# A change to a kernel

A Trainium2 kernel in raw Bass. Each change is traced through the code before it is run; then its result is given, and at the end why.

## The inputs

From the reference program:

~~~python
D_MODEL = 1024
BATCH = 1
SEQ = 512
DEPTH = 1
HEAD_DIM = 64
A_GROUPS = ((128, 1), (512, 4), (2048, 16))
A_HEADS = 4
B_Q_HEADS = 8
B_KV_HEADS = 2
B_GROUP = B_Q_HEADS // B_KV_HEADS
B_WINDOW = 128
C_HEADS = 4
X_HEADS = 4
MEM_LEN = 256
D_FF = -(-8 * D_MODEL // (3 * 256)) * 256
NUM_BUCKETS = 32
MAX_DISTANCE = 2048
BLOCK = 128
N_A_BIAS = len(A_GROUPS) * A_HEADS
N_BIAS_HEADS = N_A_BIAS + B_Q_HEADS
FGATE_BIAS = 3.0
NEG_INF = -1e30
LN_EPS = 1e-5
ALPHA = (2 * DEPTH) ** 0.25
BETA = (8 * DEPTH) ** -0.25
IN_SPLITS = (
    len(A_GROUPS) * A_HEADS * HEAD_DIM,
    len(A_GROUPS) * A_HEADS * HEAD_DIM,
    len(A_GROUPS) * A_HEADS * HEAD_DIM,
    B_Q_HEADS * HEAD_DIM,
    B_KV_HEADS * HEAD_DIM,
    B_KV_HEADS * HEAD_DIM,
    C_HEADS * HEAD_DIM,
    C_HEADS * HEAD_DIM,
    C_HEADS * HEAD_DIM,
    C_HEADS,
    3 * D_MODEL,
)
IN_WIDTH = sum(IN_SPLITS)
SPLIT_POINTS = [int(p) for p in np.cumsum(IN_SPLITS)[:-1]]
~~~

The reference program's inputs, by name, type and shape:

~~~text
x: float32 [1, 512, 1024]
mem: float32 [1, 256, 1024]
w_in: float32 [1, 1024, 6916]
b_in: float32 [1, 6916]
attn_sinks: float32 [1, 8]
w_branch_a: float32 [1, 256, 1024]
w_branch_b: float32 [1, 512, 1024]
w_branch_c: float32 [1, 256, 1024]
w_mix_out: float32 [1, 1024, 1024]
ln1_g: float32 [1, 1024]
ln1_b: float32 [1, 1024]
w_xq: float32 [1, 1024, 256]
w_xkv: float32 [1, 1024, 512]
w_xo: float32 [1, 256, 1024]
ln2_g: float32 [1, 1024]
ln2_b: float32 [1, 1024]
w_ffn_in: float32 [1, 1024, 5632]
w_ffn_out: float32 [1, 2816, 1024]
ln3_g: float32 [1, 1024]
ln3_b: float32 [1, 1024]
rel_bias: float32 [32, 20]
~~~

## The kernel

This version passes the check below. Parts that the changes do not touch are left out, as marked.

~~~python
from contextlib import ExitStack
import numpy as np
import concourse.bass as bass
from concourse import mybir
from concourse.alu_op_type import AluOpType as ALU
F32 = mybir.dt.float32
F32R = mybir.dt.float32r
BF16 = mybir.dt.bfloat16
ACT = mybir.ActivationFunctionType
P = 128
D = 1024
SEQ = 512
MEM = 256
DH = 64
KT = D // P
TT = SEQ // P
N_AH, N_G = 4, 3
N_BH, N_BKV, N_CH, N_XH = 8, 2, 4, 4
D_FF = 2816
N_BIAS = N_G * N_AH + N_BH
# ... lines 21 to 23 left out
SCALE = DH ** -0.5
# ... lines 25 to 32 left out
VBC_N = 128 + 256 + 4
# ... lines 34 to 42 left out
def table_constants():
    d1 = 2 * P - 1 - np.arange(SEG1)
    d4 = P - 1 - np.arange(SEG4)
    dist = np.concatenate([d1, 4 * d4, 4 * d4])
    bucket = t5_bucket(np.maximum(dist, 0))
    one_hot = (np.arange(N_BUCKETS)[:, None] == bucket[None]).astype(np.float32)
    a1 = np.where((d1 >= 0) & (d1 <= 128), 0.0, MASK)
    b1 = np.where((d1 >= 0) & (d1 <= 127), 0.0, MASK)
    a4 = np.where(d4 >= 0, 0.0, MASK)
    a16 = np.where((d4 >= 0) & (d4 % 4 == 0), 0.0, MASK)
    heads = [np.concatenate([b1 if h >= N_G * N_AH else a1, a4, a16]) for h in range(N_BIAS)]
    return one_hot, np.stack(heads).astype(np.float32)
# ... lines 55 to 60 stand in the diff
PVBC = 18
PQB = 22
PG = 31
PM = 63
PKX = 71
PVX = 73
PXQ = 75
PXO = 77
PF = 79
PO = PF + 2 * (D_FF // P)
P_END = PO + D_FF // P
# ... lines 72 to 80 left out
N_SELF = 12
# ... lines 82 to 87 left out
def make_jobs():
    jobs = []
    for h in range(N_AH):
# ... lines 91 to 118 left out
def make_cross_jobs():
    jobs = []
    for h in range(N_XH):
# ... lines 122 to 125 left out
def side_work(jobs):
    side = []
    for j in range(N_SELF):
# ... lines 129 to 131 left out
        if 4 <= k < N_SELF:
            items = ([("base", k, 0)] if k >= 8 else []) + [("bank", k, b) for b in range(len(jobs[k][0]))]
            for i, item in enumerate(items):
# ... lines 135 to 137 left out
def build_layer(nc, A, out):
    JOBS = make_jobs() + make_cross_jobs()
    SIDE = side_work(JOBS)
    N_JOB = len(JOBS)
    units_before, groups_before = [0], [0]
    for banks, groups in JOBS:
        units_before.append(units_before[-1] + sum(map(len, banks)))
        groups_before.append(groups_before[-1] + len(groups))
    bank_list = [(j, b) for j, (banks, _) in enumerate(JOBS) for b in range(len(banks))]
    bank_index = {jb: n for n, jb in enumerate(bank_list)}
    bank_units_end = {}
    n = 0
    for j, b in bank_list:
        n += len(JOBS[j][0][b])
        bank_units_end[(j, b)] = n
    group_list = [(j, g) for j, (_, groups) in enumerate(JOBS) for g in range(len(groups))]
    group_index = {jg: n for n, jg in enumerate(group_list)}
    acc_end, acc_of, acc_kind = [], {}, []
    for n, (j, g) in enumerate(group_list):
        grp = JOBS[j][1][g]
# ... lines 158 to 163 left out
    N_ACC = len(acc_end)
    acc_by_dve = [k == "A1" for k, _ in acc_kind]
    acc_count = []
    c_act = c_dve = 0
    for by_dve in acc_by_dve:
        c_dve += by_dve
        c_act += not by_dve
        acc_count.append(c_dve if by_dve else c_act)
    accs_after = {j: [m for m in range(N_ACC) if group_list[acc_end[m]][0] == j] for j in range(N_JOB)}
# ... lines 173 to 181 left out
    rows1 = nc.dram_tensor("rows1", (N_AH + N_BH, P, SEG1), F32, kind="Internal")
    rows4 = nc.dram_tensor("rows4", (N_AH, P, SEG4), F32, kind="Internal")
    rows16 = nc.dram_tensor("rows16", (N_AH, P, SEG16), F32, kind="Internal")
    with ExitStack() as ctx:
        def sem(name):
            return ctx.enter_context(nc.semaphore(name))
        def sb(name, shape, dt=F32, stack=None):
            return (stack or ctx).enter_context(nc.sbuf_tensor(name, shape, dt))
# ... lines 190 to 192 left out
        xt_hi = sb("xt_hi", [P, KT, SEQ], F32R)
        xt_lo = sb("xt_lo", [P, KT, SEQ], F32R)
# ... lines 195 to 202 left out
        stat_a = sb("stat_a", [P, TT, N_G, 2, N_AH])
        stat_nat = sb("stat_nat", [P, TT, N_G, 2, N_AH])
        parts = sb("parts", [P, 3, TT * N_G * 2 * N_AH], BF16)
        rest = sb("rest", [P, TT * N_G * 2 * N_AH])
        moved = sb("moved", [P, TT * 2 * 24])
        comb_min = sb("comb_min", [P, TT, N_AH])
        comb_e = sb("comb_e", [P, TT, N_G, N_AH])
        comb_z = sb("comb_z", [P, TT, N_G, N_AH])
        factor = sb("factor", [P, TT, N_G, N_AH])
        factor_s = sb("factor_s", [P, 2, TT, N_AH])
# ... lines 213 to 221 left out
        ncum_t = sb("ncum_t", [N_CH, SEQ])
# ... lines 223 to 226 left out
        with ExitStack() as st:
            memt_hi = sb("memt_hi", [P, KT, MEM], F32R, st)
            memt_lo = sb("memt_lo", [P, KT, MEM], F32R, st)
        sa = sb("sa", [P, 2, 512])
        ht = sb("ht", [P, 512])
        sb("hold_mem", [P, 2 * KT * MEM - 3 * 512])
        with ExitStack() as st:
            qk = sb("qk", [P, T_N, SEQ], F32, st)
            va = sb("va", [P, TT, 768], F32, st)
            vbc = sb("vbc", [P, TT, VBC_N], F32, st)
            tab1 = sb("tab1", [P, N_AH + N_BH, 256], F32, st)
            tab4 = sb("tab4", [P, N_AH, P], F32, st)
            tab16 = sb("tab16", [P, N_AH, P], F32, st)
            prob = sb("prob", [P, 4, 2048], F32, st)
            pt = sb("pt", [P, PT_SLOTS, 512], F32, st)
        with ExitStack() as st:
            sb("hold_qk", [P, T_N * SEQ + TT * 768 + TT * VBC_N], F32, st)
            mem_nat = sb("mem_nat", [P, 2, D], F32, st)
            sb("hold_tab", [P, (N_AH + N_BH) * 256 - 2 * D + 2 * N_AH * P], F32, st)
            x_nat = sb("x_nat", [P, TT, D], F32, st)
            one_hot = sb("one_hot", [N_BUCKETS, SEG_N], F32, st)
            seg_mask = sb("seg_mask", [N_BIAS, SEG_N], F32, st)
            seg_row = sb("seg_row", [N_BIAS, SEG_N], F32, st)
            b_rows = sb("b_rows", [54, P], F32, st)
# ... lines 251 to 256 stand in the diff
            with ExitStack() as st:
                sg = sb("sg", [P, 6, 512], F32, st)
                mt = sb("mt", [P, 3, 512], F32, st)
# ... lines 260 to 272 stand in the diff
                ox_hi = sb("ox_hi", [P, 2, SEQ], F32R, st)
                ox_lo = sb("ox_lo", [P, 2, SEQ], F32R, st)
            with ExitStack() as st:
                h_hi = sb("h_hi", [P, FF_T, SEQ], F32R, st)
                h_lo = sb("h_lo", [P, FF_T, SEQ], F32R, st)
        ps = ctx.enter_context(nc.psum_tensor("ps", [P, 8, 512], F32))
        raw_in = [sem(f"raw_in{i}") for i in range(2)]
        hi_done, lo_done, piece_done = sem("hi_done"), sem("lo_done"), sem("piece_done")
        x_in = [sem(f"x_in{t}") for t in range(TT)]
        mem_in, small_in, resid_in = sem("mem_in"), sem("small_in"), sem("resid_in")
        const_ready = sem("const_ready")
# ... lines 284 to 286 left out
        proj_out = sem("proj_out")
        score_ps, ncum_ps, base_ready, diag_ready = sem("score_ps"), sem("ncum_ps"), sem("base_ready"), sem("diag_ready")
        neg_ready, exp_done, rsum_ready = sem("neg_ready"), sem("exp_done"), sem("rsum_ready")
        prob_dve, prob_pool = sem("prob_dve"), sem("prob_pool")
        esink_done = sem("esink_done")
        pt_ps, pt_act, pt_dve, av_done = sem("pt_ps"), sem("pt_act"), sem("pt_dve"), sem("av_done")
        acc_act, acc_dve = sem("acc_act"), sem("acc_dve")
# ... lines 294 to 297 left out
        fparts_ready, back_ps, factor_ready = sem("fparts_ready"), sem("back_ps"), sem("factor_ready")
        abs_ready, act_f, lparts_ready, cum_ps, cum_ready, cumt_ps, cumt_out = (
            sem("abs_ready"), sem("act_f"), sem("lparts_ready"), sem("cum_ps"), sem("cum_ready"), sem("cumt_ps"), sem("cumt_out"))
        o_hi_done, o_lo_done = sem("o_hi_done"), sem("o_lo_done")
# ... lines 302 to 312 left out
        POOL_SCALES = (1, 3)
        def scale_units(j):
            for banks in JOBS[j][0]:
                for kind, h, t, _, cols, at in banks:
                    if kind == "A0":
                        f = factor[:, t, 0, h:h + 1]
                    elif kind in ("A1", "A2"):
                        f = factor_s[:, 0 if kind == "A1" else 1, t, h:h + 1]
                    else:
                        n = stat_col(kind, h, t)
                        f = rsum[:, n:n + 1]
# ... lines 324 to 329 stand in the diff
            hi, lo = w_hi[p % 2], w_lo[p % 2]
            i, slot = piece_place(p)
            r = raw[slot]
            if p == PQB + 4:
                return r[:, 0:1024], hi[:, 0:1024], lo[:, 0:1024]
            if PVBC <= p < PQB:
                n = 2 * VBC_N
                return r[:, i * n:(i + 1) * n], hi[:, 0:n], lo[:, 0:n]
            if is_tile_piece(p):
                v = r[:, :].rearrange("p (k c) -> p k c", k=KT)[:, :, i * P:(i + 1) * P]
                return v, hi[:, :].rearrange("p (k c) -> p k c", k=KT), lo[:, :].rearrange("p (k c) -> p k c", k=KT)
# ... lines 341 to 351 left out
        def chunk_loads(c):
            r = raw[c % 2]
            k8 = r[:, :].rearrange("p (k c) -> p k c", k=KT)
# ... lines 355 to 363 left out
            if p < PQB:
                k0 = 4 * (c - 9)
                v = r[:, 0:4 * VBC_N].rearrange("p (k c) -> p k c", k=4)
                return [(v[:, :, 0:128], w_in[:, k0:k0 + 4, VB0:VB0 + 128]),
                        (v[:, :, 128:VBC_N], w_in[:, k0:k0 + 4, VC0:VC0 + 260])]
# ... lines 369 to 371 left out
            if c == 13:
                return [(r[:, 0:1024].rearrange("p (k c) -> p k c", k=KT), w_in[:, :, KB:KB + 128])]
# ... lines 374 to 396 left out
        def _(sp):
            sp.dma_start(x_nat[:, 0, :], A["x"][0, 0:P, :]).then_inc(x_in[0], 16)
            sp.dma_start(raw[0][:, :].rearrange("p (k c) -> p k c", k=KT), chunk_loads(0)[0][1]).then_inc(raw_in[0], 16)
# ... lines 400 to 410 left out
            for i in range(N_PAIR):
                for q in range(4):
                    sp.wait_ge(lo_done, i * 8 + (PG + 2 * q - 2))
                    k8 = raw[q % 2][:, :].rearrange("p (k c) -> p k c", k=KT)
# ... lines 415 to 420 left out
            for c in range(CM, CF):
                load(c)
                if c == CM:
                    sp.wait_ge(o_lo_done, KT)
                    sp.dma_start(resid[:, :, :], A["x"][0].rearrange("(t p) n -> p t n", p=P)).then_inc(resid_in, 16)
                    for i, w in enumerate(("ln1_g", "ln1_b")):
                        sp.dma_start(gb[:, i, :], A[w][0:1, :].to_broadcast([P, D])).then_inc(gb_in, 16)
            sp.wait_ge(gb_done, 2 * TT)
            for i, w in enumerate(("ln2_g", "ln2_b")):
                sp.dma_start(gb[:, i, :], A[w][0:1, :].to_broadcast([P, D])).then_inc(gb_in, 16)
            for i in range(FF_PAIR):
                for q in range(2):
                    sp.wait_ge(lo_done, i * 4 + (PF + 2 * q - 2))
                    n0 = i * 256 + q * D_FF
                    sp.dma_start(raw[q][:, :].rearrange("p (k c) -> p k c", k=KT),
                                 w_f1[:, :, n0:n0 + 256]).then_inc(raw_in[q], 16)
            sp.wait_ge(gb_done, 4 * TT)
            for i, w in enumerate(("ln3_g", "ln3_b")):
# ... lines 439 to 448 left out
        def _(pool):
# ... lines 450 to 473 left out
            copies = ((rows1, 0, 0, N_AH, 0, SEG1), (rows1, N_AH, N_G * N_AH, N_BH, 0, SEG1),
                      (rows4, 0, N_AH, N_AH, SEG1, SEG4), (rows16, 0, 2 * N_AH, N_AH, SEG1 + SEG4, SEG16))
# ... lines 476 to 480 left out
            for tab, rows, nh, width, cols in ((tab1, rows1, N_AH + N_BH, SEG1, 256), (tab4, rows4, N_AH, SEG4, P),
                                               (tab16, rows16, N_AH, SEG16, P)):
                for h in range(nh):
                    pool.dma_start(tab[:, h, :], bass.AP(rows, h * P * width + P - 1, [[width - 1, P], [1, cols]])).then_inc(table_in, 16)
            def scale_probs(j):
                for v, f in scale_units(j):
                    pool.tensor_scalar(v, v, f, None, ALU.mult).then_inc(prob_pool, 1)
            def mask_diagonals(j):
                for kind, h, t, _, cols, at in sorted(sum(JOBS[j][0], []), key=lambda u: u[2]):
# ... lines 490 to 492 left out
            pool.wait_ge(factor_ready, 2)
            for j in POOL_SCALES:
                scale_probs(j)
            for j in range(8, N_SELF):
# ... lines 497 to 523 left out
        def _(act):
            def split(p):
# ... lines 526 to 530 left out
                act.copy(hi, src).then_inc(hi_done, 1)
            def turn_drain(n, count):
                t, hf = n // 2, n % 2
                act.wait_ge(turned, count + 1)
                act.copy(xt_hi[:, 4 * hf:4 * hf + 4, t * P:(t + 1) * P],
                         ps[:, 2 * t + hf, :].rearrange("p (k c) -> p k c", k=4)).then_inc(turn_hi, 1)
            def exps(j, b):
                units = JOBS[j][0][b]
                first = bank_units_end[(j, b)] - len(units)
                for u, (kind, h, t, _, cols, at) in enumerate(units):
# ... lines 541 to 560 left out
            def pt_drain(n):
                if n % 2 == 0:
                    j, g = group_list[n]
                    act.wait_ge(pt_ps, n + 1)
                    if n >= PT_SLOTS:
                        act.wait_ge(av_done, n - PT_SLOTS + 1)
                    w = P * len(JOBS[j][1][g][0])
                    dst = ptx if j >= N_SELF else pt
                    act.copy(dst[:, n % PT_SLOTS, 0:w], ps[:, 4 + n % 2, 0:w]).then_inc(pt_act, 1)
            def acc_drain(m):
# ... lines 571 to 574 left out
                act.wait_ge(av_done, acc_end[m] + 1)
                src = ps[half_, 6 + m % 2, :]
                if kind == "X":
                    act.copy(ox_hi[half_, h // 2, :], src).then_inc(acc_act, 1)
                    return
                tile = {"A0": 0, "B": T_QB, "C": T_QC}[kind] + h // 2
                act.copy(qk[half_, tile, :], src).then_inc(acc_act, 1)
# ... lines 582 to 586 left out
            for p in range(0, 18):
                split(p + 1)
                if p == PQA + 3:
                    for n in range(4):
                        act.wait_ge(mem_turned, n + 1)
                        m, hf = n // 2, n % 2
                        act.copy(memt_hi[:, 4 * hf:4 * hf + 4, m * P:(m + 1) * P],
                                 ps[:, 2 + n, :].rearrange("p (k c) -> p k c", k=4)).then_inc(mem_hi, 1)
            for what, n in FRONT:
                if what == "scores":
                    for b in range(len(JOBS[n][0])):
                        exps(n, b)
                elif what == "piece":
                    split(n + 1)
                    if n == 22:
                        act.wait_ge(abs_ready, 1)
                        act.activation(fl[:, 1, :, :], fl[:, 0, :, :], ACT.Exp).then_inc(act_f, 1)
                        act.wait_ge(act_f, 1)
                        act.activation(fl[:, 2, :, :], fl[:, 1, :, :], ACT.Ln, bias=1.0).then_inc(act_f, 1)
# ... lines 606 to 611 stand in the diff
                if n + 2 < G:
                    pt_drain(n + 2)
                for m in range(N_ACC):
                    if acc_end[m] == n - 1:
                        acc_drain(m)
                for what, j, b in (SIDE[n] if n < G else []):
                    if what == "base":
                        fox_base(j)
# ... lines 620 to 631 stand in the diff
                    p = PG + q
                    np_, wrap = (p + 1, 0) if q < 7 else (PG, 1)
                    if last and q == 7:
                        split(PM)
                    else:
                        gate_split(i, np_ - PG, wrap)
                    if q < 6:
                        br, b = q // 2, q % 2
                        act.wait_ge(piece_done, i * 8 + (p + 1))
                        act.activation(sg[:, q, :], ps[:, q, :], ACT.Sigmoid,
                                       bias=bias_t[:, bass.ds(i * 2 + (30 + 8 * br + b), 1)]).then_inc(sig_done, 1)
            def gate_split(i, q, wrap):
# ... lines 644 to 650 left out
                v = raw[slot][:, :].rearrange("p (k c) -> p k c", k=KT)[:, :, (q % 2) * P:(q % 2 + 1) * P]
                act.copy(w_hi[p % 2][:, :].rearrange("p (k c) -> p k c", k=KT), v).then_inc(hi_done, 1)
# ... lines 653 to 669 left out
            def outputs_drain(j):
                for n in range(groups_before[j], groups_before[j + 1]):
                    pt_drain(n)
                for m in accs_after[j]:
# ... lines 674 to 678 left out
            for j in range(N_SELF, N_JOB):
                for b in range(2):
                    exps(j, b)
                if j >= N_SELF + 2:
# ... lines 683 to 688 left out
            def ffn_split(i, q, wrap):
# ... lines 690 to 693 left out
                v = raw[slot][:, :].rearrange("p (k c) -> p k c", k=KT)[:, :, (q % 2) * P:(q % 2 + 1) * P]
                act.copy(w_hi[p % 2][:, :].rearrange("p (k c) -> p k c", k=KT), v).then_inc(hi_done, 1)
# ... lines 696 to 705 left out
            def out_split(n):
# ... lines 707 to 709 left out
                act.copy(w_hi[p % 2][:, :], raw[(n // 2) % 2][:, (n % 2) * 1024:(n % 2 + 1) * 1024]).then_inc(hi_done, 1)
# ... lines 711 to 718 left out
        def _(dve):
# ... lines 720 to 724 left out
            def f32(ap):
                return ap.bitcast(F32)
            def rest_of(p):
                dve.wait_ge(hi_done, p + 1)
                src, hi, lo = raw_piece(p)
                dve.tensor_tensor(lo, src, f32(hi), ALU.subtract).then_inc(lo_done, 1)
            def turn_drain(n, count):
# ... lines 732 to 734 left out
                dve.tensor_tensor(xt_lo[at], ps[:, 2 * t + hf, :].rearrange("p (k c) -> p k c", k=4),
                                  f32(xt_hi[at]), ALU.subtract).then_inc(turn_lo, 1)
            def split3(dst, src, tmp):
                link(dve.tensor_copy(dst[:, 0, :], src))
                link(dve.tensor_tensor(tmp, src, dst[:, 0, :], ALU.subtract))
                link(dve.tensor_copy(dst[:, 1, :], tmp))
                link(dve.tensor_tensor(tmp, tmp, dst[:, 1, :], ALU.subtract))
                return dve.tensor_copy(dst[:, 2, :], tmp)
            def strided(bank):
                return ps[:, bank, :].rearrange("p (i s) -> p s i", s=4)
            def drain_piece(p):
                if p == PV0 + 1:
                    dve.wait_ge(piece_done, p + 1)
                    for b in range(2):
                        dve.tensor_tensor(va[:, 2 * b:2 * b + 2, 0:256], ps[:, b, :].rearrange("p (t c) -> p t c", t=2),
                                          bv[:, 0:256].unsqueeze(1).broadcast_to([P, 2, 256]), ALU.add).then_inc(proj_out, 1)
                elif p == PV12 + 3:
                    dve.wait_ge(piece_done, p + 1)
                    for t in range(TT):
                        dve.tensor_tensor(va[:, t, 256:768], ps[:, 2 + t, :], bv[:, 256:768], ALU.add).then_inc(proj_out, 1)
                elif PQA <= p < PVBC:
                    n = p - PQA
                    dve.wait_ge(piece_done, p + 1)
                    bank = (6, 7, 0, 1)[n % 4]
                    if n < 6:
                        if n % 6 < 2:
                            dst, src = qk[:, n, :], ps[:, bank, :]
                        else:
                            dst, src = qk[:, n, :].rearrange("p (s i) -> p s i", s=4), strided(bank)
                        dve.tensor_scalar(dst, src, bias_t[:, n:n + 1], SCALE, ALU.add, ALU.mult).then_inc(proj_out, 1)
                    else:
                        for hf in range(2):
                            half_ = slice(64 * hf, 64 * hf + 64)
                            dst, src = qk[half_, T_KA + 2 * (n - 6) + hf, :], ps[half_, bank, :]
                            if n % 6 >= 2:
                                dst, src = dst.rearrange("p (s i) -> p s i", s=4), src.rearrange("p (i s) -> p s i", s=4)
                            ins = dve.tensor_scalar(dst, src, bias_t[half_, n:n + 1], None, ALU.add)
                        ins.then_inc(proj_out, 1)
                elif p == PVBC + 3:
                    dve.wait_ge(piece_done, p + 1)
                    for t in range(TT):
                        dve.tensor_tensor(vbc[:, t, :], ps[:, 4 + t, 0:VBC_N], bv[:, 768:768 + VBC_N], ALU.add).then_inc(proj_out, 1)
                    dve.wait_ge(proj_out, 18 + 4)
                    dve.scalar_tensor_tensor(out=fl[:, 0, :, :], in0=vbc[:, :, 384:388], scalar=-1.0,
                                             in1=vbc[:, :, 384:388], op0=ALU.mult, op1=ALU.min).then_inc(abs_ready, 1)
# ... lines 780 to 786 stand in the diff
                            for hf in range(2):
                                ins = dve.tensor_scalar(qk[64 * hf:64 * hf + 64, T_KB + 2 * kv + hf, :], ps[64 * kv:64 * kv + 64, bank, :],
                                                        bias_t[64 * kv:64 * kv + 64, 22:23], None, ALU.add)
                        ins.then_inc(proj_out, 1)
                    elif n < 7:
                        tile, col = (T_QB + n, 18 + n) if n < 4 else (T_QC + n - 5, 24 + n - 5)
                        dve.tensor_scalar(qk[:, tile, :], ps[:, bank, :], bias_t[:, col:col + 1], SCALE,
                                          ALU.add, ALU.mult).then_inc(proj_out, 1)
                    else:
                        for hf in range(2):
                            half_ = slice(64 * hf, 64 * hf + 64)
                            ins = dve.tensor_scalar(qk[half_, T_KC + 2 * (n - 7) + hf, :], ps[half_, bank, :],
                                                    bias_t[half_, 26 + n - 7:27 + n - 7], None, ALU.add)
                        ins.then_inc(proj_out, 1)
            def scores_out(j, banks=None):
                for b in banks or range(len(JOBS[j][0])):
                    units = JOBS[j][0][b]
                    dve.wait_ge(score_ps, bank_index[(j, b)] + 1)
                    bank = score_bank(j, b)
                    for kind, h, t, c0, cols, at in units:
# ... lines 807 to 815 left out
                        else:
                            c = stat_col(kind, h, t)
                            nm = nmax[:, c:c + 1]
                            if kind == "B":
                                bias, start = tab1[:, N_AH + h, 256 - cols:256], neg_sink[:, h:h + 1]
# ... lines 821 to 825 left out
                        dve.tensor_tensor_reduce(dst, ps[:, bank, c0:c0 + cols], bias, -1.0, start, ALU.add, ALU.min,
                                                 nm).then_inc(neg_ready, 1)
            def sums_out(j):
                if j < N_AH:
                    return
                kind = JOBS[j][1][0][2]
                h0 = JOBS[j][1][0][3]
# ... lines 833 to 840 left out
                dve.wait_ge(rsum_ready, j - N_AH + 1)
            def scale_probs(j, part=slice(0, None)):
                for v, f in list(scale_units(j))[part]:
                    dve.tensor_scalar(v, v, f, None, ALU.mult).then_inc(prob_dve, 1)
            def pt_drain(n):
                if n % 2 == 1:
                    j, g = group_list[n]
                    dve.wait_ge(pt_ps, n + 1)
                    if n >= PT_SLOTS:
                        dve.wait_ge(av_done, n - PT_SLOTS + 1)
                    w = P * len(JOBS[j][1][g][0])
                    dst = ptx if j >= N_SELF else pt
                    dve.tensor_copy(dst[:, n % PT_SLOTS, 0:w], ps[:, 4 + n % 2, 0:w]).then_inc(pt_dve, 1)
            def acc_drain(m):
                kind, h = acc_kind[m]
                half_ = slice(64 * (h % 2), 64 * (h % 2) + 64)
                if kind == "X":
                    dve.wait_ge(acc_act, acc_count[m])
                    dve.tensor_tensor(ox_lo[half_, h // 2, :], ps[half_, 6 + m % 2, :], f32(ox_hi[half_, h // 2, :]),
                                      ALU.subtract).then_inc(oxl_done, 1)
                elif acc_by_dve[m]:
                    dve.wait_ge(av_done, acc_end[m] + 1)
                    dve.wait_ge(acc_act, acc_count[m - 1])
                    o = qk[half_, h // 2, :].rearrange("p (i s) -> p i s", s=4)
                    dve.tensor_tensor(o, ps[half_, 6 + m % 2, :].rearrange("p (s i) -> p i s", s=4), o,
                                      ALU.add).then_inc(acc_dve, 1)
# ... lines 867 to 869 left out
            for hf in range(2):
                dve.memset(qk[64 - 64 * hf:128 - 64 * hf, T_KA + hf:T_KA + 12:2, :], 0.0).then_inc(zero_ready, 1)
# ... lines 872 to 879 left out
            for p in range(0, 18):
                rest_of(p + 1)
                drain_piece(p)
                if p == PQA + 3:
                    for n in range(4):
                        m, hf = n // 2, n % 2
                        dve.wait_ge(mem_hi, n + 1)
                        at = (slice(None), slice(4 * hf, 4 * hf + 4), slice(m * P, (m + 1) * P))
                        dve.tensor_tensor(memt_lo[at], ps[:, 2 + n, :].rearrange("p (k c) -> p k c", k=4),
                                          f32(memt_hi[at]), ALU.subtract).then_inc(mem_lo, 1)
            dve.wait_ge(table_in, 16 * (N_AH + N_BH + 2 * N_AH))
            for what, n in FRONT:
                if what == "scores":
                    scores_out(n)
                elif what == "piece":
# ... lines 895 to 900 stand in the diff
                                                 op0=ALU.min, op1=ALU.subtract).then_inc(dve_step, 1)
                        chain[0] += 1
                        dve.wait_ge(dve_step, chain[0])
                        split3(lparts, logf[:, :, :].rearrange("p t h -> p (t h)"),
                               fl[:, 0, :, :].rearrange("p t h -> p (t h)")).then_inc(lparts_ready, 1)
                    if n == 23:
                        dve.wait_ge(exp_done, units_before[N_AH])
                        split3(parts, stat_a[:, :, :, :, :].rearrange("p t g d h -> p (t g d h)"), rest[:, :]).then_inc(parts_ready, 1)
                elif what == "forward":
                    dve.wait_ge(cum_ps, 1)
# ... lines 911 to 923 left out
                    dve.tensor_tensor(comb_e[:, :, :, :], comb_min[:, :, :].unsqueeze(2).broadcast_to([P, TT, N_G, N_AH]),
                                      stat_nat[:, :, :, 0, :], ALU.subtract).then_inc(diff_ready, 1)
# ... lines 926 to 930 left out
                    link(dve.tensor_tensor(factor[:, :, :, :], comb_e[:, :, :, :],
                                           comb_min[:, :, :].unsqueeze(2).broadcast_to([P, TT, N_G, N_AH]), ALU.mult))
                    dve.wait_ge(moved_ps, 1)
                    split3(parts[:, :, 0:48], factor[:, :, :, :].rearrange("p t g h -> p (t g h)"),
                           rest[:, 0:48]).then_inc(fparts_ready, 1)
                elif what == "back":
                    dve.wait_ge(cumt_ps, 1)
                    dve.tensor_scalar(ncum_t[:, :], ps[0:N_CH, 3, :], -1.0, None, ALU.mult).then_inc(cumt_out, 1)
                    dve.wait_ge(back_ps, 1)
                    link(dve.tensor_copy(moved[:, 0:96], ps[:, 2, 0:96]))
                    msw = moved[:, 0:96].rearrange("p (g s c h) -> p g s c h", g=2, s=TT, c=3)
# ... lines 942 to 953 stand in the diff
                if n + 2 < G:
                    pt_drain(n + 2)
                for m in range(N_ACC):
                    if acc_end[m] == n - 1:
                        acc_drain(m)
                for what, j, b in (SIDE[n] if n < G else []):
                    if what == "bank":
                        scores_out(j, [b])
                if n < G:
                    j, g = group_list[n]
                    if g == 0 and j > 0:
                        scale_quarters(j + 1, 3, 4)
                    if g == 1 and j + 2 < N_SELF:
# ... lines 967 to 976 stand in the diff
                dve.wait_ge(hi_done, (i + wrap) * 8 + (p + 1))
                v = raw[slot][:, :].rearrange("p (k c) -> p k c", k=KT)[:, :, (q % 2) * P:(q % 2 + 1) * P]
                s = p % 2
                dve.tensor_tensor(w_lo[s][:, :].rearrange("p (k c) -> p k c", k=KT), v,
                                  f32(w_hi[s][:, :]).rearrange("p (k c) -> p k c", k=KT), ALU.subtract).then_inc(lo_done, 1)
            MERGE_STEPS = 6
            def gate_iteration(i, last):
                for q in range(8):
                    if last and q == 7:
                        rest_of(PM)
                    else:
                        gate_rest(i, (q + 1) % 8, (q + 1) // 8)
                    if q >= 6:
# ... lines 990 to 1010 left out
                        dve.tensor_tensor(ml, mt[:, 0, :], f32(mh), ALU.subtract).then_inc(merge_step, 1)
# ... lines 1012 to 1046 left out
            for hf in range(2):
                dve.memset(kx[64 - 64 * hf:128 - 64 * hf, hf:N_XH:2, :], 0.0).then_inc(zero_ready, 1)
            for n in range(2):
                rest_of(PVX + n)
                dve.wait_ge(piece_done, PKX + n + 1)
                for hf in range(2):
                    half_ = slice(64 * hf, 64 * hf + 64)
                    ins = dve.tensor_copy(kx[half_, 2 * n + hf, :], ps[half_, n, 0:MEM])
# ... lines 1055 to 1066 left out
            def outputs_drain(j):
                for n in range(groups_before[j], groups_before[j + 1]):
                    pt_drain(n)
                for m in accs_after[j]:
                    acc_drain(m)
            for j in range(N_SELF, N_JOB):
                scores_out(j)
                if j >= N_SELF + 1:
                    sums_out(j - 1)
                    scale_probs(j - 1)
                if j >= N_SELF + 2:
                    outputs_drain(j - 2)
            sums_out(N_JOB - 1)
            scale_probs(N_JOB - 1)
# ... lines 1081 to 1086 left out
            def ffn_rest(i, q, wrap):
# ... lines 1088 to 1090 left out
                v = raw[slot][:, :].rearrange("p (k c) -> p k c", k=KT)[:, :, (q % 2) * P:(q % 2 + 1) * P]
                dve.tensor_tensor(w_lo[s][:, :].rearrange("p (k c) -> p k c", k=KT), v,
                                  f32(w_hi[s][:, :]).rearrange("p (k c) -> p k c", k=KT), ALU.subtract).then_inc(lo_done, 1)
            def out_rest(n):
                p = PO + n
                dve.wait_ge(hi_done, p + 1)
                dve.tensor_tensor(w_lo[p % 2][:, :], raw[(n // 2) % 2][:, (n % 2) * 1024:(n % 2 + 1) * 1024],
                                  f32(w_hi[p % 2][:, :]), ALU.subtract).then_inc(lo_done, 1)
            def ffn_iteration(i, last):
                for q in range(4):
# ... lines 1101 to 1104 left out
                    if q >= 2:
# ... lines 1106 to 1117 left out
                        dve.tensor_tensor(hl, ht[:, :], f32(hh), ALU.subtract).then_inc(h_done, 1)
# ... lines 1119 to 1126 left out
        def _(pe):
# ... lines 1128 to 1131 left out
            def tile_piece(p, bank, x_hi=xt_hi, x_lo=xt_lo, cols=SEQ):
                s = p % 2
                wh, wl = (w[s][:, :].rearrange("p (k c) -> p k c", k=KT) for w in (w_hi, w_lo))
                for k in range(KT):
                    ins = mm3(ps[:, bank, 0:cols], wh[:, k, :], wl[:, k, :], x_hi[:, k, :], x_lo[:, k, :], k == 0, k == KT - 1)
                ins.then_inc(piece_done, 1)
# ... lines 1138 to 1141 left out
            def v_piece(p, k0, nk, cols, place, pick, x_hi=xt_hi, x_lo=xt_lo, tiles=TT):
                s = p % 2
                wh, wl = (w[s][:, 0:nk * cols].rearrange("p (k c) -> p k c", k=nk) for w in (w_hi, w_lo))
                for kk in range(nk):
                    k = k0 + kk
                    for t in range(tiles):
                        bank, c0, first, last = place(t)
                        ins = mm3(ps[:, bank, c0:c0 + cols], pick(x_hi, k, t), pick(x_lo, k, t), wh[:, kk, :], wl[:, kk, :],
                                  k == 0, k == KT - 1)
                ins.then_inc(piece_done, 1)
            def turn(src, t, bank):
                for hf in range(2):
                    for k in range(4):
                        ins = pe.transpose(ps[:, bank + hf, k * P:(k + 1) * P], src[:, t, (4 * hf + k) * P:(4 * hf + k + 1) * P],
# ... lines 1156 to 1174 left out
            for p in range(PQA, PVBC):
# ... lines 1176 to 1179 left out
                elif n == 2:
                    pe.wait_ge(proj_out, 2)
                elif n >= 4:
                    pe.wait_ge(proj_out, 6 + n - 3)
                tile_piece(p, (6, 7, 0, 1)[n % 4])
                if n == 3:
                    pe.wait_ge(mem_in, 16)
                    pe.wait_ge(proj_out, 6)
# ... lines 1188 to 1190 left out
            def operands(kind, h, t):
# ... lines 1192 to 1195 left out
                if kind == "A0":
                    return qk[:, T_QA + h // 2, rows], qk[:, T_KA + h, band]
                if kind in ("A1", "A2"):
                    g = int(kind[1])
                    return qk[:, T_QA + 2 * g + h // 2, rows], qk[:, T_KA + 4 * g + h, rows]
                if kind == "B":
                    return qk[:, T_QB + h // 2, rows], qk[:, T_KB + 2 * (h // 4) + h % 2, band]
                return qk[:, T_QC + h // 2, rows], qk[:, T_KC + h, 0:(t + 1) * P]
# ... lines 1204 to 1210 left out
            def scores(j, banks=None):
                for b in banks or range(len(JOBS[j][0])):
                    units = JOBS[j][0][b]
                    bank = score_bank(j, b)
                    prev = [(jj, bb) for jj, bb in bank_list if jj < j and score_bank(jj, bb) == bank]
                    if prev:
                        pe.wait_ge(neg_ready, bank_units_end[prev[-1]])
                    for kind, h, t, c0, cols, at in units:
                        q, k = operands(kind, h, t)
                        ins = pe.matmul(ps[:, bank, c0:c0 + cols], q, k, start=True, stop=True)
                    ins.then_inc(score_ps, 1)
            def v_tile(kind, h, kb):
                if kind == "A0":
                    return va[:, kb, h * DH:(h + 1) * DH]
                if kind in ("A1", "A2"):
                    g = int(kind[1])
                    return va[:, kb, 256 * g + h * DH:256 * g + (h + 1) * DH]
                if kind == "B":
                    return vbc[:, kb, (h // 4) * DH:(h // 4 + 1) * DH]
                if kind == "C":
                    return vbc[:, kb, 128 + h * DH:128 + (h + 1) * DH]
                return vx[:, kb, h * DH:(h + 1) * DH]
# ... lines 1233 to 1239 stand in the diff
                for c, at in enumerate(offs):
                    ins = pe.transpose(ps[:, 4 + n % 2, c * P:(c + 1) * P], buf[:, SLOT(j), at:at + P], ident[:, :])
                ins.then_inc(pt_ps, 1)
            def times_v(n):
                j, g = group_list[n]
                _, products, kind, h, first, last = JOBS[j][1][g]
                m = acc_of[n]
                pe.wait_ge(pt_act if n % 2 == 0 else pt_dve, n // 2 + 1)
                if first and m >= 2:
                    if acc_kind[m - 2][0] == "X":
                        pe.wait_ge(oxl_done, m - 2 - (N_ACC - N_XH) + 1)
                    else:
                        pe.wait_ge(acc_dve if acc_by_dve[m - 2] else acc_act, acc_count[m - 2])
                hf = slice(64 * (h % 2), 64 * (h % 2) + 64)
                src = ptx if j >= N_SELF else pt
                for i, (kb, c0, cols, q0) in enumerate(products):
                    ins = pe.matmul(ps[hf, 6 + m % 2, q0:q0 + cols], v_tile(kind, h, kb), src[:, n % PT_SLOTS, c0:c0 + cols],
                                    start=(first and i == 0), stop=(last and i == len(products) - 1), skip_group_check=True)
                ins.then_inc(av_done, 1)
            def outputs(j):
                g0, g1 = groups_before[j], groups_before[j + 1]
# ... lines 1261 to 1265 left out
            pe.wait_ge(proj_out, 18)
            pe.wait_ge(zero_ready, 2)
            for what, n in FRONT:
                if what == "scores":
                    scores(n)
                elif what == "piece":
                    p = n
                    pe.wait_ge(lo_done, p + 1)
                    if p < PQB:
                        v_piece(p, 2 * (p - PVBC), 2, VBC_N, lambda t: (4 + t, 0, 0, 0), natural)
# ... lines 1276 to 1282 stand in the diff
                    pv = parts[:, :, :].rearrange("p c (t g x) -> p c t g x", t=TT, g=N_G)
                    for t in range(TT):
                        for g in range(2):
                            at = (t * 2 + g) * 24
                            for s in range(TT):
                                c = P * t - s + 3
                                ins = pe.matmul(ps[:, 0, at:at + 24], spread[:, c:c + P], pv[:, :, s, g + 1, :],
                                                start=(s == 0), stop=(s == TT - 1))
                    ins.then_inc(moved_ps, 1)
                    pe.wait_ge(lparts_ready, 1)
                    lv = lparts[:, :, :].rearrange("p c (t h) -> p c t h", t=TT)
# ... lines 1294 to 1298 left out
                else:
                    pe.wait_ge(cum_ready, 1)
                    for t in range(TT):
                        ins = pe.transpose(ps[0:N_CH, 3, t * P:(t + 1) * P], cum[:, t, :], ident[:, :])
                    ins.then_inc(cumt_ps, 1)
                    pe.wait_ge(fparts_ready, 1)
                    fv = parts[:, :, 0:48].rearrange("p c (t g h) -> p c t g h", t=TT, g=N_G)
                    for g in range(2):
                        for s in range(TT):
                            at = (g * TT + s) * 12
                            for t in range(TT):
                                c = 384 + s - P * t
                                ins = pe.matmul(ps[:, 2, at:at + 12], shift[:, c:c + 4 * (P - 1) + 1:4], fv[:, :, t, g + 1, :],
                                                start=(t == 0), stop=(t == TT - 1))
# ... lines 1313 to 1324 stand in the diff
                        key_gates(j)
                    else:
                        scores(j, [b])
            pe.wait_ge(pt_act, (groups_before[N_SELF] + 1) // 2)
            pe.wait_ge(pt_dve, groups_before[N_SELF] // 2)
            pe.wait_ge(acc_act, c_act - N_XH)
            pe.wait_ge(acc_dve, N_AH)
            pe.wait_ge(neg_ready, units_before[N_SELF])
            pe.wait_ge(base_ready, TT * N_CH)
            with pe.Fori(0, N_PAIR) as i:
                for q in range(6):
# ... lines 1336 to 1341 left out
                    tile_piece(p, q)
                for b in range(2):
                    p = PG + 6 + b
                    pe.wait_ge(lo_done, i * 8 + (p + 1))
                    pe.wait_ge(o_lo_done, KT)
                    pe.wait_ge(sig_done, i * 6 + (1 if b == 0 else 4))
                    wh, wl = (w[p % 2][:, :].rearrange("p (k c) -> p k c", k=KT) for w in (w_hi, w_lo))
                    for bank, (k0, k1) in zip((6, 7, 0) if b == 0 else (1, 2, 3), ((0, 2), (2, 6), (6, 8))):
                        for k in range(k0, k1):
                            ins = mm3(ps[:, bank, :], wh[:, k, :], wl[:, k, :], o_hi[:, k, :], o_lo[:, k, :], k == k0, k == k1 - 1)
# ... lines 1352 to 1384 left out
            rows_product(PM, KT, m_hi, m_lo, mix_ready, MIX_ORDER)
            for n in range(2):
# ... lines 1387 to 1389 left out
                tile_piece(PKX + n, n, memt_hi, memt_lo, MEM)
# ... lines 1391 to 1403 left out
            for n in range(2):
                pe.wait_ge(lo_done, PXQ + n + 1)
                tile_piece(PXQ + n, n)
            pe.wait_ge(xq_out, 2)
            pe.wait_ge(zero_ready, 5)
            for j in range(N_SELF, N_JOB):
                scores(j)
                if j >= N_SELF + 2:
# ... lines 1412 to 1414 left out
            def xo_ready(k):
                if k == 0:
                    pe.wait_ge(oxl_done, N_XH)
# ... lines 1418 to 1421 left out
            with pe.Fori(0, FF_PAIR) as i:
                for q in range(4):
# ... lines 1424 to 1429 left out
                    tile_piece(p, q)
# ... lines 1431 to 1438 left out
def v_piece_two(pe, p, w_hi, w_lo, x_hi, x_lo, ps, k0, tiles, place, mm3, pick):
    wh, wl = (w[p % 2][:, :].rearrange("p (k c) -> p k c", k=4) for w in (w_hi, w_lo))
    for kk in range(4):
        k = k0 + kk
        for t in range(tiles):
            bank, c0 = place(t)
            a_hi, a_lo = pick(x_hi, k, t), pick(x_lo, k, t)
            dst = ps[:, bank, c0:c0 + 256]
# ... lines 1447 to 1449 left out
            ins = pe.matmul(dst, a_hi, wl[:, kk, :], start=False, stop=(k == KT - 1), skip_group_check=True)
# ... lines 1451 to 1453 left out
def kernel(**inputs):
# ... lines 1455 to 1461 left out
    out = nc.dram_tensor("out", (1, SEQ, D), F32, kind="ExternalOutput").ap()
# ... lines 1463 to 1465 left out
~~~

## The check

Each version is built for the chip and then run in the instruction-level simulator with its race detector on. The run must end, and the outputs must be finite and agree with the reference within bounds. A version can fail by a data race, a semaphore race, a deadlock, NaN or inf, wrong values, a read of memory that it has not written, or a refusal by the build. The simulator fills memory that was never written with NaN and refuses most reads of bytes that still belong to an earlier tile.

## Change 1, to the kernel above

~~~diff
--- before.py
+++ after.py
@@ -55,6 +55,7 @@
 T_QA, T_KA, T_QB, T_N = 0, 6, 18, 22
 T_KB, T_KC, T_QC = T_KA, T_KA + 4, T_KA + 8
 OUT_TILES = [0, 1, T_QB, T_QB + 1, T_QB + 2, T_QB + 3, T_QC, T_QC + 1]
+N_OUT_AB = 6
 PV0 = 0
 PV12 = 2
 PQA = 6
@@ -251,6 +252,7 @@
             rel = sb("rel", [N_BUCKETS, N_BIAS], F32, st)
             sb("hold_p", [P, 4 * 2048 - TT * D - 3 * SEG_N - P - N_BIAS], F32, st)
             bv = sb("bv", [P, 768 + VBC_N], F32, st)
+        PAD_V = TT * (768 + VBC_N) - KT * SEQ
         with ExitStack() as keep:
             resid = sb("resid", [P, TT, D], F32, keep)
             gb = sb("gb", [P, 2, D], F32, keep)
@@ -260,13 +262,14 @@
                 sb("pad", [P, 512], F32, st)
                 with ExitStack() as st2:
                     o_hi = sb("o_hi", [P, KT, SEQ], F32R, st2)
+                    sb("pad_v", [P, PAD_V], F32, st2)
                     o_lo = sb("o_lo", [P, KT, SEQ], F32R, st2)
                     m_hi = sb("m_hi", [P, KT, SEQ], F32R, st2)
                     m_lo = sb("m_lo", [P, KT, SEQ], F32R, st2)
                 kx = sb("kx", [P, N_XH, MEM], F32, st)
                 vx = sb("vx", [P, 2, N_XH * DH], F32, st)
                 zero = sb("zero", [P, 256], F32, st)
-                sb("hold_o", [P, 2 * KT * SEQ - N_XH * MEM - 2 * N_XH * DH - 256], F32, st)
+                sb("hold_o", [P, 2 * KT * SEQ + PAD_V - N_XH * MEM - 2 * N_XH * DH - 256], F32, st)
                 qx = sb("qx", [P, 2, SEQ], F32, st)
                 probx = sb("probx", [P, 4, 1024], F32, st)
                 ptx = sb("ptx", [P, PT_SLOTS, 512], F32, st)
@@ -324,6 +327,9 @@
                     yield (probx if kind == "X" else prob)[:, SLOT(j), at:at + cols], f
         def scaled_before(j):
             return sum(units_before[k + 1] - units_before[k] for k in range(j + 1) if (k in POOL_SCALES) == (j in POOL_SCALES))
+        def scaled_for(j, g):
+            after = len(sum(JOBS[j][0], [])) - (3, 4, 8, 12)[g] if j < N_AH else 0
+            return scaled_before(j) - after
         def score_bank(j, b):
             return b if j < N_SELF else 2 * (j % 2) + b
         def raw_piece(p):
@@ -606,6 +612,8 @@
                 elif what == "forward":
                     act.wait_ge(diff_ready, 1)
                     act.activation(comb_e[:, :, :, :], comb_e[:, :, :, :], ACT.Exp).then_inc(comb_exp, 1)
+            def out_hi(m):
+                act.copy(o_hi[:, m, :], qk[:, OUT_TILES[m], :]).then_inc(o_hi_done, 1)
             G = groups_before[N_SELF]
             pt_drain(0)
             for n in range(G + 1):
@@ -620,12 +628,17 @@
                 for what, j, b in (SIDE[n - 1] if n else []):
                     if what == "bank":
                         exps(j, b)
-            for m, tile in enumerate(OUT_TILES):
-                if m == 0:
-                    act.wait_ge(av_done, groups_before[N_SELF])
-                    act.wait_ge(acc_dve, N_AH)
-                    act.wait_ge(acc_act, c_act - N_XH)
-                act.copy(o_hi[:, m, :], qk[:, tile, :]).then_inc(o_hi_done, 1)
+                m = n - groups_before[9]
+                if 0 <= m < N_OUT_AB:
+                    if m == 0:
+                        act.wait_ge(av_done, groups_before[8])
+                        act.wait_ge(acc_dve, N_AH)
+                        act.wait_ge(acc_act, acc_count[accs_after[7][-1]])
+                    out_hi(m)
+            act.wait_ge(av_done, groups_before[N_SELF])
+            act.wait_ge(acc_act, c_act - N_XH)
+            for m in range(N_OUT_AB, KT):
+                out_hi(m)
             act.wait_ge(o_lo_done, KT)
             def gate_iteration(i, last):
                 for q in range(8):
@@ -780,7 +793,7 @@
                 elif PQB <= p < PG:
                     n = p - PQB
                     dve.wait_ge(piece_done, p + 1)
-                    bank = 4 + n % 4
+                    bank = 4 + (n + 3) % 4
                     if n == 4:
                         dve.wait_ge(score_ps, bank_index[(N_AH - 1, 3)] + 1)
                         for kv in range(2):
@@ -895,6 +908,9 @@
                     if n + 1 < PG:
                         rest_of(n + 1)
                     drain_piece(n)
+                    if n == 28:
+                        dve.wait_ge(factor_ready, 2)
+                        scale_probs(0)
                     if n == 23:
                         dve.wait_ge(act_f, 2)
                         dve.scalar_tensor_tensor(out=logf[:, :, :], in0=vbc[:, :, 384:388], scalar=0.0, in1=fl[:, 2, :, :],
@@ -942,12 +958,13 @@
                     for g in range(2):
                         link(dve.tensor_tensor(factor_s[:, g, :, :], msw[:, g, :, 0, :], msw[:, g, :, 1, :], ALU.add))
                         dve.tensor_tensor(factor_s[:, g, :, :], factor_s[:, g, :, :], msw[:, g, :, 2, :], ALU.add).then_inc(factor_ready, 1)
-            dve.wait_ge(factor_ready, 2)
-            scale_probs(0)
             def scale_quarters(j, a, b):
                 if j < N_SELF and j not in POOL_SCALES:
                     n = units_before[j + 1] - units_before[j]
                     scale_probs(j, slice(n * a // 4, n * b // 4))
+            def out_lo(m):
+                dve.wait_ge(o_hi_done, m + 1)
+                dve.tensor_tensor(o_lo[:, m, :], qk[:, OUT_TILES[m], :], f32(o_hi[:, m, :]), ALU.subtract).then_inc(o_lo_done, 1)
             G = groups_before[N_SELF]
             pt_drain(1)
             for n in range(G + 1):
@@ -967,10 +984,12 @@
                         sums_out(j + 2)
                     if g >= 1:
                         scale_quarters(j + 2, g - 1, 3 if g == len(JOBS[j][1]) - 1 else g)
+                m = n - groups_before[9]
+                if 0 <= m < N_OUT_AB:
+                    out_lo(m)
             rest_of(PG)
-            for m, tile in enumerate(OUT_TILES):
-                dve.wait_ge(o_hi_done, m + 1)
-                dve.tensor_tensor(o_lo[:, m, :], qk[:, tile, :], f32(o_hi[:, m, :]), ALU.subtract).then_inc(o_lo_done, 1)
+            for m in range(N_OUT_AB, KT):
+                out_lo(m)
             def gate_rest(i, q, wrap):
                 p = PG + q
                 slot = (q // 2) % 2
@@ -1233,7 +1252,7 @@
             def turn_probs(n):
                 j, g = group_list[n]
                 offs = JOBS[j][1][g][0]
-                pe.wait_ge(prob_pool if j in POOL_SCALES else prob_dve, scaled_before(j))
+                pe.wait_ge(prob_pool if j in POOL_SCALES else prob_dve, scaled_for(j, g))
                 if n >= 2:
                     pe.wait_ge(pt_act if n % 2 == 0 else pt_dve, (n - 2) // 2 + 1)
                 buf = probx if j >= N_SELF else prob
@@ -1276,7 +1295,7 @@
                     else:
                         m = p - PQB
                         pe.wait_ge(proj_out, 22 if m < 4 else 22 + m - 3)
-                        tile_piece(p, 4 + m % 4)
+                        tile_piece(p, 4 + (m + 3) % 4)
                 elif what == "forward":
                     pe.wait_ge(neg_ready, units_before[4])
                     pe.wait_ge(parts_ready, 1)
@@ -1313,12 +1332,14 @@
                     ins.then_inc(back_ps, 1)
             pe.wait_ge(factor_ready, 2)
             pe.wait_ge(cumt_out, 1)
-            pe.wait_ge(proj_out, 22 + 9)
+            pe.wait_ge(proj_out, 22 + 7)
             turn_probs(0)
             turn_probs(1)
             for n in range(groups_before[N_SELF]):
                 if n + 2 < groups_before[N_SELF]:
                     turn_probs(n + 2)
+                if n in (0, 2):
+                    pe.wait_ge(proj_out, 22 + (8 if n == 0 else 9))
                 times_v(n)
                 for what, j, b in SIDE[n]:
                     if what == "base":
~~~

### Trace

1. The hunks, in order.
 - `N_OUT_AB = 6`: a constant over `OUT_TILES` = 0, 1, 18..21, then 14, 15.
 - `PAD_V`: 4·(768+388) − 8·512 = 4624 − 4096 = 528 floats.
 - `pad_v` sits between `o_hi` and `o_lo`, and `hold_o` grows by `PAD_V`.
 - `scaled_for(j, g)`: a smaller wait count for jobs 0..3.
 - ACT: `out_hi(m)` for m < 6 moves into the group loop at n = `groups_before[9]` + m; m = 6, 7 stay after it.
 - DVE: piece drains move to bank `4 + (n + 3) % 4`; `scale_probs(0)` moves to FRONT piece 28; `out_lo` moves into the loop for m < 6.
 - PE: the same bank rotation, `scaled_for` in `turn_probs`, and the `proj_out` wait split into 22+7, 22+8 and 22+9.

2. Layout. `resid` + `gb` = 4096 + 2048, and `sg` + `mt` + `pad` = 3072 + 1536 + 512, in all 11264 floats. `qk` is 22·512 = 11264. So `o_hi` starts exactly where `va` starts. `va` is 4·768 = 3072 = 6·512, so `o_hi[:, 0:6]` covers `va` and nothing of `vbc`; tiles 6 and 7 cover 1024 of the 1552 floats of `vbc`. After the pad, `o_lo` starts at 11264 + 4624, which is `tab1`. `tab1` is 12·256 = 3072 = 6·512, so `o_lo[:, 0:6]` covers `tab1` exactly, and tiles 6 and 7 fall on `tab4` and `tab16`. `m_hi` and `m_lo` then fill `prob` (8192) exactly.

3. Does the later layout still fit? `kx`, `vx` and `zero` keep the start of `o_hi`. `hold_o` with its 528 extra puts `qx` at the start of `m_hi`, as before relative to it. The end of `ox_lo` is 19984 + 1024 + 4096 + 512·PT_SLOTS + 2048 = 27152 + 512·PT_SLOTS, under the end of `pt` at 19984 + 8192 + 512·PT_SLOTS = 28176 + 512·PT_SLOTS. The peak does not grow.

4. Can ACT overwrite `va` while PE still reads it? `v_tile` gives `va` only for the A kinds, jobs 0..3. The m = 0 copy stands behind `act.wait_ge(av_done, groups_before[8])`, so every product of jobs 0..7 is finished. B and C read `vbc`, which tiles 0..5 do not touch. Closed by that wait. Tiles 6 and 7 come after `act.wait_ge(av_done, groups_before[N_SELF])`, which ends the `vbc` reads.

5. Are the source tiles final? Tiles 0 and 1 get the A0 copy on ACT and the A1 add on DVE; `acc_dve` is awaited to `N_AH` = 4. Tiles 18..21 get the B copies on ACT; `acc_act` is awaited to `acc_count[accs_after[7][-1]]`, and that accumulator is an ACT one since only "A1" goes to DVE. ACT has issued those drains by n = `groups_before[9]`, because `acc_drain(m)` runs at n = `acc_end[m]` + 1. For tiles 14 and 15, `acc_act` is awaited to `c_act - N_XH`, all self accumulators.

6. `out_lo` writes over `tab1`. The printed reader is the DVE `tensor_tensor_reduce` for B; A0's branch is left out. B jobs end at job 7, and their ACT exponentials must wait for `neg_ready`; ACT reaches `out_hi(0)` only after job 7's products. `out_lo` waits on `o_hi_done`, so the table reads are finished through that chain. The body of `mask_diagonals` on Pool is left out; nothing printed has it read a table.

7. Could `out_lo` at trip n close a cycle? DVE waits for ACT's `out_hi` in the same trip. ACT gets there after `pt_drain(n + 2)`, its accumulator drains, its `SIDE[n]` base work and `exps` of `SIDE[n - 1]`. Those need PE's `turn_probs(n + 2)` and `times_v(n - 1)`, plus DVE's `scores_out` from trip n − 1. `turn_probs(n + 2)` needs `prob` scaled for its job: `scale_quarters(j + 1, 3, 4)` runs at g = 0 of the job before, at the latest earlier in DVE's own trip n. DVE's `pt_drain(n + 2)` and `scores_out` also precede `out_lo`. ACT waits on nothing that DVE issues after `out_lo`, so no cycle appears.

8. Does m reach 5? Causal C with four 128-row tiles has 1+2+3+4 = 10 blocks a head; with 512-wide groups that is at least three groups a job. Jobs 9, 10 and 11 give about nine trips, enough for six.

9. Banks. With (n+3)%4 the pieces n = 0..8 use 7, 4, 5, 6, 7, 4, 5, 6, 7 on both PE and DVE. Pieces 0..3 wait for `proj_out` 22, all four `vbc` drains of banks 4..7. Piece m = 4 waits 23, which is piece 0's drain of the same bank 7; m = 8 waits 27, piece 4's drain of bank 7.

10. The split wait. `turn_probs(0)` and `(1)` write banks 4 and 5, last used by pieces 5 and 6; 22+7 means pieces 0..6 are drained. `times_v(0)` starts accumulator 0 in bank 6, last used by piece 7; the wait 22+8 precedes it. `times_v(1)` stays in accumulator 0 if A0 has two groups, and accumulator 1 in bank 7 starts at group 2, where 22+9 is awaited. The four entries of (3, 4, 8, 12) fit groups of A0, A0, A1, A2. The Trainium skill's PSUM page says two engines on one bank × quadrant collide; here each bank has its drain awaited first.

11. Can SIDE scores read an unprojected tile in trip 0 or 1? B needs pieces 0..4, covered by 29. C keys are pieces 7 and 8, and C is jobs 8..11. The job placement in `side_work` is partly left out, but `SLOT` has four places and job 8's slot is job 4's, far beyond trip 2.

12. `scaled_for`. A has seven A0 blocks (1+2+2+2), four A1 units and four A2 units, 12 in all. Job 0 waits `prob_dve` 3, 4, 8, 12; job 2 waits 15, 16, 20, 24; Pool's jobs 1 and 3 run alike. Is 3 enough for the first group? Taken by key block, blocks (t0,k0), (t1,k0), (t1,k1), (t2,k1) touch t = 0..2, three units; the remaining three reach t = 3, four units. This needs units in order A0 by t, A1, A2; `make_jobs` is left out. `scale_quarters` takes three units at a time in that list's order, and `prob_dve` rises only in `scale_probs`, so counts are ordered. For j ≥ 4 the conditional gives 0, the old wait.

13. `scale_probs(0)` at piece 28. DVE waits `factor_ready` 2, which DVE itself raises in "back". If "back" came after piece 28 in FRONT, this would hang; FRONT is left out. "forward" needs the `parts_ready` raised at piece 23, leaving pieces 24..27 as room. The probabilities are complete: `dve.wait_ge(exp_done, units_before[N_AH])` stood at piece 23. The factors are covered by the `factor_ready` wait.

14. No fault is found in the printed lines. The riskiest new access is `o_hi[:, 0:6]` over `va` during the loop; `act.wait_ge(av_done, groups_before[8])` closes it, helped by the exact 3072-float fit. What remains open is the hidden order of FRONT (a hang) and of A's units (a race on `prob`). The forecast is a pass.

Verdict before the run: it passes the check (chance of passing: 84 in 100).

### Result

The version passed the check.

## Why change 1 passed

A near version failed with a data race:

~~~text
RaceCondition: Single-core race (core 0)
READ(vbc) without proper synchronization with prior op WRITE(o_lo) which is DVE instruction #424, but this READ is only synchronized with DVE instructions through #423.
Prior Instruction I-1937 : DVE TensorTensor wait:S[o_hi_done]>=1 out=[dt.float32r@o_lo_set:[[4096, 128], [1, 512]]] in=[dt.float32@qk_set:[[11264, 128], [1, 512]], dt.float32@o_hi_set:[[4096, 128], [1, 512]]] op=AluOpType.subtract  update:S[o_lo_done]++1
[cut]
~~~

From that version to this one:

~~~diff
--- before.py
+++ after.py
@@ -253,4 +253,5 @@
             sb("hold_p", [P, 4 * 2048 - TT * D - 3 * SEG_N - P - N_BIAS], F32, st)
             bv = sb("bv", [P, 768 + VBC_N], F32, st)
+        PAD_V = TT * (768 + VBC_N) - KT * SEQ
         with ExitStack() as keep:
             resid = sb("resid", [P, TT, D], F32, keep)
@@ -262,4 +263,5 @@
                 with ExitStack() as st2:
                     o_hi = sb("o_hi", [P, KT, SEQ], F32R, st2)
+                    sb("pad_v", [P, PAD_V], F32, st2)
                     o_lo = sb("o_lo", [P, KT, SEQ], F32R, st2)
                     m_hi = sb("m_hi", [P, KT, SEQ], F32R, st2)
@@ -268,5 +270,5 @@
                 vx = sb("vx", [P, 2, N_XH * DH], F32, st)
                 zero = sb("zero", [P, 256], F32, st)
-                sb("hold_o", [P, 2 * KT * SEQ - N_XH * MEM - 2 * N_XH * DH - 256], F32, st)
+                sb("hold_o", [P, 2 * KT * SEQ + PAD_V - N_XH * MEM - 2 * N_XH * DH - 256], F32, st)
                 qx = sb("qx", [P, 2, SEQ], F32, st)
                 probx = sb("probx", [P, 4, 1024], F32, st)
~~~

The break could come from `out_lo(0)`, now issued at n = `groups_before[9]`, while PE may still run the C products of jobs 9 to 11, which read `vbc`. The line that keeps it right is `sb("pad_v", [P, PAD_V], F32, st2)`, with `PAD_V` = 4624 − 4096 = 528 floats. It moves `o_lo` from float 15360 to 15888, the end of `vbc`, so `o_lo[:, 0:6]` covers exactly the 3072 floats of `tab1`.

Without it, `o_lo[:, 0, :]` lies on floats 1024 to 1535 of `vbc`'s 1552, which hold value columns of token tiles 2 and 3. The near version's message names that pair: READ(vbc) against WRITE(o_lo), DVE instruction #424, waiting only for `o_hi_done` ≥ 1. The reader is likely a C matmul in `times_v`; the message does not print it. The `av_done` wait placed before that first `o_hi` copy asks for `groups_before[8]` alone, and its `acc_dve` and `acc_act` waits cover only jobs 0 to 7, so C products can be pending.

In the kernel before the change the same overlap was safe, because every `o_hi` copy, and so every `o_lo` write, followed `act.wait_ge(av_done, groups_before[N_SELF])`. The overlap comes from the code's sizes; the ordering requirement is the message's.

On a chip. No chip run of this version is shown, and a pass in the simulator leaves that open.

The trace in hindsight. Step 2 decided it: it adds the layout up, puts `o_lo` at `tab1` and keeps tiles 0 to 5 of both tensors off `vbc`. Step 6 then orders the `tab1` reads. No step's conclusion is false, but step 12 misstates a sum: seven A0 blocks, four A1 units and four A2 units are 15, and the 12 holds only when the seven A0 blocks are counted as four units, one for each t; its waits of 3, 4, 8, 12 and 15, 16, 20, 24 use that 12 and are right. Step 14 names `o_hi` over `va` as the riskiest access; the failure shown by the near run was `o_lo` over `vbc`, which step 2 had excluded by sizes without stressing it.

Steps 8, 10, 11, 12 and 13 rest partly on left-out lines: the group lists, unit order, `SLOT`, and the order of `FRONT`. Step 6 leaves A0's table reads and `mask_diagonals` unseen. The pass settles these for the simulator: no hang at piece 28, and no race found on `prob` or `tab1`.

To carry over. When a write into a buffer laid over older ones moves ahead of the last wait, add up both layouts in elements and match each early tile to the buffer under it and that buffer's last reader; here 528 floats separated a race from a pass.
